# A change to a kernel

A Trainium2 kernel in raw Bass. Each change is traced through the code before it is run; then its result is given, and at the end why.

## The inputs

From the reference program:

~~~python
D_MODEL = 1024
BATCH = 1
SEQ = 1024
DEPTH = 1
CHUNK = 64
EPS = 1e-6
D_MIX = D_MODEL
CONV_K = 4
SSD_HEADS = 8
SSD_HEAD_DIM = 64
SSD_DIM = SSD_HEADS * SSD_HEAD_DIM
SSD_GROUPS = 2
SSD_STATE = 128
SSD_CONV_DIM = SSD_DIM + 2 * SSD_GROUPS * SSD_STATE
ATT_HEADS = 4
ATT_KV_HEADS = 2
ATT_HEAD_DIM = 64
ATT_DIM = ATT_HEADS * ATT_HEAD_DIM
ATT_KV_DIM = ATT_KV_HEADS * ATT_HEAD_DIM
WINDOW = 128
WIN_CHUNKS = WINDOW // CHUNK
GDN_HEADS = 4
GDN_HEAD_K = 64
GDN_HEAD_V = 64
GDN_KDIM = GDN_HEADS * GDN_HEAD_K
GDN_DIM = GDN_HEADS * GDN_HEAD_V
GDN_CONV_DIM = 2 * GDN_KDIM + GDN_DIM
FF = ((8 * D_MODEL // 3 + 255) // 256) * 256
IN_SIZES = (ATT_DIM, ATT_KV_DIM, ATT_KV_DIM,
            SSD_DIM, SSD_CONV_DIM, SSD_HEADS,
            GDN_CONV_DIM, GDN_DIM, GDN_HEADS, GDN_HEADS)
IN_COLS = sum(IN_SIZES)
GRID_W = 64
HEAD_DIM = 64
N_Q_HEADS = 8
N_KV_HEADS = 2
GQA_GROUP = N_Q_HEADS // N_KV_HEADS
ATTN_WIDTH = N_Q_HEADS * HEAD_DIM
Q_BLOCK = 128
CHUNK_2 = 128
def setup_inputs(seed=0):
    out = dict(first_inputs(seed))
    for name, value in second_inputs(seed + 1).items():
        if name != "x":
            out[name + "_2"] = value
    return out
def setup_inputs(seed=0):
    import zlib
    import numpy as np
    out = dict(_drawn_inputs(seed))
    spreads = {}
    factors = {'attn_sinks': 64.0,
     'ssd_conv_b': 5.304,
     'gdn_dt_bias': 33.688,
     'gdn_norm_w': 3.557,
     'norm_gain_2': 3.81,
     'q_gain_2': 8.0,
     'k_gain_2': 8.0,
     'ln_v_gain_2': 8.0,
     'ln_v_bias_2': 33.575,
     'b_spatial_2': 8.0,
     'b_merge_2': 8.0,
     'gdn_A_log': 8.0}
    for name, (base, spread) in spreads.items():
        noise = np.random.default_rng([zlib.crc32(name.encode()), seed]).standard_normal(out[name].shape)
        drawn = base * np.exp(spread * noise) if base else spread * noise
        out[name] = __import__('jax').numpy.asarray(drawn.astype(out[name].dtype))
    for name, factor in factors.items():
        out[name] = (out[name] * factor).astype(out[name].dtype)
    return out
~~~

## The kernel

This version passes the check below. Parts that the changes do not touch are left out, as marked.

~~~python
from contextlib import ExitStack
from itertools import islice
import numpy as np
import concourse.bass as bass
from concourse import mybir
F32 = mybir.dt.float32
F32R = mybir.dt.float32r
BF16 = mybir.dt.bfloat16
I32 = mybir.dt.int32
ALU = mybir.AluOpType
ACT = mybir.ActivationFunctionType
AX = mybir.AxisListType.X
P = 128
T = 1024
NT = T // P
D = 1024
KD = D // P
FF = 2816
NF = FF // P
EPS = 1e-6
NEG = -1e30
SWDGE_RING = 1024
SBUF_BASE = SWDGE_RING + 128
O_AQ, O_AK, O_AV, O_SZ, O_XBC, O_DT, O_QKV, O_GZ, O_B = 0, 256, 384, 512, 1024, 2048, 2056, 2824, 3080
O2_Q, O2_K, O2_V, O2_GA, O2_U, O2_VI, O2_GB, O2_M = 0, 512, 640, 768, 1280, 1792, 2304, 2816
def consts_of_shapes():
# ... lines 27 to 40 left out
    inv = (10000.0 ** (-np.arange(0, 32, 2, dtype=np.float32) / 32)).astype(np.float32)
# ... lines 42 to 44 left out
    st = np.stack([-sin, sin], 2).reshape(T, 64)
    two = [np.tile(m, (1, 2)).reshape(NT, P, 2 * 64).transpose(1, 0, 2).reshape(P, NT * P) for m in (ct, st)]
    return np.ascontiguousarray(c1), np.ascontiguousarray(np.concatenate(two, 1).astype(np.float32))
C_ID, C_UP, C_BLK, C_B32, C_LV, C_NEG, C_ALI = 0, 128, 256, 384, 512, 768, 896
C_END = C_ALI + 4 * 256
def weight_units():
    ws, units = [], []
    def add(name, kt, row, pieces, kinds):
        ws.append((name, kt, row, pieces))
        per = (1024 // kt) // P
        assert len(kinds) == per
        for s, kind in enumerate(kinds):
            units.append(dict(w=len(ws) - 1, kt=kt, sub=s, kind=kind, last=s == per - 1))
# ... lines 58 to 75 left out
    def gate(f):
        add("ffn_w_gate", 8, 0, [(128 * f, 128)], [("gate", f)])
    def up(f):
        add("ffn_w_up", 8, 0, [(128 * f, 128)], [("up", f)])
# ... lines 80 to 109 left out
NORMED = (3, 6, 7)
def ffn_groups():
    return [(f, min(4, NF - f)) for f in range(0, NF, 4)]
def schedule(units):
    by = {u["kind"]: n for n, u in enumerate(units)}
    s, late, begun = [], [], set()
    def begin(kds, before, between):
        begun.update(kds)
        s.extend(before + [("half", (by[kd], 0)) for kd in kds] + between + [("half", (by[kd], 1)) for kd in kds])
    def run(kinds, after=lambda kd: []):
        for kd in kinds:
            if kd not in begun:
                s.append(("unit", by[kd]))
            s.extend([x for d, x in late if d <= 0])
            late[:] = [(d - 1, x) for d, x in late if d > 0] + list(after(kd))
    def flush():
        s.extend([it for _, it in sorted(late, key=lambda x: x[0])])
        late.clear()
    s.append(("cols", 0))
    begin([("conv", 0), ("conv", 1)], [("norm", (0, 0))], [("norm", (0, 1))])
    run([("conv", j) for j in range(14)], lambda kd: [(0, ("convT", kd[1]))] if kd[1] not in (6, 7) else [])
    run([("sm", 0)], lambda kd: [(0, ("smT", 0)), (1, ("prep", 0)), (2, ("acs", 0))])
    run([("z", j) for j in range(6)], lambda kd: [(0, ("zT", kd[1]))])
    run([("aq", 0), ("aq", 1), ("ak", 0)])
    run([("av", 0)], lambda kd: [(0, ("avT", 0))])
    flush()
    s += [("pa", 0), ("pa", 1), ("rk", 0)]
    for c in range(NT):
        s += [("rk", c + 1)] * (c + 1 < NT) + [("rj", c)] + [("pa", c + 2)] * (c + 2 < NT)
    steps = iter(range(31))
    s += [("sa", 0), ("as", 0), ("sg", 0)]
    for c in range(NT):
        more = c + 1 < NT
        s += [("yo", c)] + [("sa", c + 1)] * more + [("ap", c)] + [("inv", n) for n in islice(steps, 3 * (c > 0))]
        s += [("yd", c)] + [("as", c + 1)] * more + [("st", c), ("ao", c)] + [("inv", n) for n in islice(steps, 3 * (c > 0))]
        s += [("sg", c + 1)] * more + [("sn", c // 4)] * (c % 4 == 3)
    assert next(steps, None) is None
    def chunk(c):
        return [("gx", c), ("ly", (c, 5)), ("lx", (c, 5)), ("ly", (c, 6)), ("lx", (c, 6)), ("uw", c)] if c < NT else []
    s += [("gi", 0)] + chunk(0) + chunk(1)[:2]
    for c in range(NT):
        ahead = chunk(c + 1)[2:]
        s += [("r1", c)] + ahead[:2] + [("r2", c)] + ahead[2:] + chunk(c + 2)[:2]
        s += [("gn", n) for n in range(len(NORMED) - 1) if NORMED[n] == c]
    begin([("wo", 0), ("wo", 1)], [("mx", 0)], [("gn", len(NORMED) - 1), ("mx", 1), ("load", 0)])
    run([("wo", j) for j in range(8)], lambda kd: [(0, ("woT", kd[1]))])
    flush()
    begin([("gate", 0), ("up", 0)], [("resid", (0, 0)), ("norm", (1, 0)), ("resid", (0, 1))], [("norm", (1, 1))])
    s.append(("load", 5))
    run([u["kind"] for u in units if u["kind"][0] in ("gate", "up", "down")],
        lambda kd: [(0, ("downT", kd[1][1]))] if kd[0] == "down" and kd[1][0] == len(ffn_groups()) - 1 else [])
# ... lines 161 to 168 left out
    def scores(n):
        return [("a2s", n)] if n < 2 * pairs else []
    def exps(n):
        return [("a2e", n)] if n < 2 * pairs else []
# ... lines 173 to 196 left out
def products_of(item):
    kind, a = item
    made = {"sa": ["bc0", "bc1"], "rk": ["kT", "qT"], "rj": ["kq0", "kq1"]}
    if kind in made:
        return made[kind]
    if kind == "lx":
        return ["x", "t"] if a[1] == 5 else ["t"]
    return list(range({"cols": 1, "norm": 8, "mx": 8, "smT": 1, "acs": 1, "convT": 2, "zT": 2, "avT": 2, "woT": 2,
                       "downT": 2, "q2T": 2, "q2B": 4, "v2T": 2, "viT": 2, "ln": 2, "a2x": 1, "a2v": 0 if kind != "a2v" or a[1] else 1, "a2o": 1,
                       "a2t": 1, "sp": 1, "wo2T": 2, "ly": 1, "uw": 1, "pa": 1, "sg": 1, "yo": 1, "yd": 1, "st": 1, "r1": 1, "r2": 1,
                       "as": 2, "ap": 2, "ao": 1}.get(kind, 0)))
def build_program(nc, a, out):
# ... lines 209 to 212 left out
    assert [x[1] if x[0] == "unit" else x[1][0] for x in sched if x[0] == "unit" or x[0] == "half" and x[1][1]] \
        == list(range(len(units)))
    prod, n = {}, 0
    for it in sched:
# ... lines 217 to 220 left out
    for it in sched:
# ... lines 222 to 228 left out
    z_dram = nc.dram_tensor("z_spill", [T, 768], F32).ap()
    x2_dram = nc.dram_tensor("x2_spill", [T, D], F32).ap()
    a_blocks = nc.dram_tensor("a_blocks", [NT, 4, 4, 32, 32], F32).ap()
    x_blocks = nc.dram_tensor("x_blocks", [2, P, 1024], F32).ap()
    ctx = ExitStack()
    with ctx:
        def sem(name):
            return ctx.enter_context(nc.semaphore(name))
        def sbuf(name, shape, kb, dt=F32):
            return nc.alloc_sbuf_tensor_at(name, [P] + list(shape), dt, offset=SBUF_BASE + int(kb * 1024), align_bytes=8)
# ... lines 239 to 250 left out
        alog = sbuf("alog", [12], 106.5625)
        dskip = sbuf("dskip", [8], 106.625)
        sinkb = sbuf("sinkb", [4], 106.6875)
        ss = sbuf("ss", [NT], 106.75)
# ... lines 255 to 266 left out
        BC = sbuf("BC", [4, T], 108)
        xs = sbuf("xs", [NT, 512], 124)
        Bt = sbuf("Bt", [NT, 256], 140)
        qkv = sbuf("qkv", [NT, 768], 148)
        aqT = sbuf("aqT", [2, T], 172)
# ... lines 272 to 275 left out
        eacs = sbuf("eacs", [NT, 12], 194.25)
        dts = sbuf("dts", [NT, 16], 194.625)
        beta = sbuf("beta", [NT, 4], 195.125)
        bge = sbuf("bge", [NT, 4], 195.25)
# ... lines 280 to 288 left out
        atts = sbuf("atts", [NT, 256], 203.5)
        amx = sbuf("amx", [4], 221.5)
        anm = sbuf("anm", [4], 221.5625)
        ads = sbuf("ads", [4], 221.625)
        asum = sbuf("asum", [4], 221.6875)
        aden = sbuf("aden", [4], 221.75)
        SQ = [sbuf(f"SQ{c}", [4, 2, P], 4 * c) for c in range(NT)]
        qT = sbuf("qT", [NT, 2, P], 32)
        cd = sbuf("cd", [NT, 12], 220.75)
        ed = sbuf("ed", [NT, 12], 222)
        cdc = sbuf("cdc", [NT, 2], 221.125)
        nss_s = sbuf("nss_s", [NT, 2], 222.375)
        nrs_s = sbuf("nrs_s", [NT, 2], 222.4375)
        nss_g = sbuf("nss_g", [NT, 4], 222.5)
        nrs_g = sbuf("nrs_g", [NT, 4], 222.625)
        ded = sbuf("ded", [NT, 8], 220.5)
        Eg = [sbuf(f"Eg{i}", [4, P], 48 + 2 * i) for i in range(2)]
        kTp = [sbuf(f"kTp{i}", [4, P], 52 + 2 * i) for i in range(2)]
        kk = [sbuf(f"kk{i}", [2, P], 56 + i) for i in range(2)]
        kb = [sbuf(f"kb{i}", [256], 58 + i) for i in range(2)]
        E = [sbuf(f"E{i}", [8, P], 40 + 4 * i) for i in range(2)]
        xc = [sbuf(f"xc{i}", [512], 48 + 4 * i) for i in range(2)]
        xd = [sbuf(f"xd{i}", [512], 50 + 4 * i) for i in range(2)]
        AB = sbuf("AB", [32, 32], 56)
        Sst = sbuf("Sst", [512], 60)
        mixs = [sbuf(f"mixs{i}", [512], 212.5 + 2 * i) for i in range(2)]
        zs = [sbuf(f"zs{i}", [512], 216.5 + 2 * i) for i in range(2)]
        X = [sbuf(f"X{i}", [4, P], 172 + 6 * i) for i in range(2)]
        XT = [sbuf(f"XT{i}", [4, P], 174 + 6 * i) for i in range(2)]
        Y = [sbuf(f"Y{i}", [4, P], 176 + 6 * i) for i in range(2)]
        uw = [sbuf(f"uw{i}", [512], 184 + 2 * i) for i in range(2)]
        kbv = [sbuf(f"kbv{i}", [3, 256], 40 + 4 * i) for i in range(2)]
        zg = sbuf("zg", [NT, 256], 195.5)
        vn = sbuf("vn", [256], 62)
        Sbd = sbuf("Sbd", [2, P], 63)
        o1 = sbuf("o1", [256], 211.5)
        tS = sbuf("tS", [2, P], 211.5)
        gsq = sbuf("gsq", [64], 221.1875)
# ... lines 327 to 331 left out
        accT = sbuf("accT", [KD, T], 172)
        sg = [sbuf(f"sg{i}", [T], 204 + 4 * i) for i in range(2)]
        ft = sbuf("ft", [T], 212)
        fo = [sbuf(f"fo{i}", [NT, 2, 512], 32 * i)[:, :, 1, :] for i in range(2)]
# ... lines 336 to 352 left out
        PT = [[sbuf(f"PT{i}_{k}", [512], 196 + 4 * i + 2 * k, F32R) for k in range(2)] for i in range(4)]
# ... lines 354 to 374 left out
        G = [ctx.enter_context(nc.psum_tensor(f"gemm{i}", [P, T], F32)) for i in range(2)]
        S = [ctx.enter_context(nc.psum_tensor(f"side{i}", [P, 512], F32)) for i in range(4)]
        con_loaded, rest_loaded, small_loaded = sem("con_loaded"), sem("rest_loaded"), sem("small_loaded")
        x_loaded = [sem(f"x_loaded{i}") for i in range(NT)]
        raw_loaded = [sem(f"raw_loaded{i}") for i in range(4)]
        w_split = sem("w_split")
        pool_hi = sem("pool_hi")
        gemm_done = [sem(f"gemm_done{i}") for i in range(2)]
        gemm_read = [sem(f"gemm_read{i}") for i in range(2)]
        side_done = [sem(f"side_done{i}") for i in range(4)]
        side_read = [sem(f"side_read{i}") for i in range(4)]
        act_step, dve_step = sem("act_step"), sem("dve_step")
        N = {k: sem(k) for k in (
            "init_done", "ss_ready", "diag_ready", "hi_ready", "conv_acc", "conv_act", "sm_abs", "sm_exp", "inv_done", "x_exp",
            "sm_arg", "beta_ready", "da_ready", "eacs_ready", "prep_done", "att_max", "att_exp", "rec_kb",
            "rec_vn", "rec_S", "mix_ssd", "mix_gdn", "gated", "sq_gdn", "kbv_ready", "resid_done", "f_hi", "f_lo", "rope_done", "gb_used",
            "mean_done", "ln_done", "a2_max", "split_hi", "split_lo", "y_done", "yT_hi", "yT_lo", "final_done",
            "ga_gated", "pt_used", "fold_ready", "tok_sq", "kx_ready", "ed_ready", "ded_ready", "o_summed", "sq_ssd",
            "ssd_rs", "gdn_rs", "pool_step", "sq_part", "rs_ready")}
        z_out = [sem(f"z_out{i}") for i in range(2)]
        z_in = [sem(f"z_in{i}") for i in range(2)]
        zg_in, a_out, a_in, x_out, x_in = (sem(x) for x in ("zg_in", "a_out", "a_in", "x_out", "x_in"))
        res_loaded, x2_out, gain_loaded, rope_loaded, ln_loaded, x2_in, out_stored = (
            sem(x) for x in ("res_loaded", "x2_out", "gain_loaded", "rope_loaded", "ln_loaded", "x2_in",
                             "out_stored"))
        first_after = unit_of["vi", 0]
        def wide(n):
            return n if n < first_after else n + NT * 8
        def scores_number(h):
            return first_after + h
        def gemm_product(eng, n):
            eng.wait_ge(gemm_done[n % 2], wide(n) // 2 + 1)
        def gemm_consumed(eng, n):
            eng.wait_ge(gemm_read[n % 2], wide(n) // 2 + 1)
        def scores_product(eng, h):
            w = scores_number(h)
            eng.wait_ge(gemm_done[w % 2], w // 2 + 1)
            return G[w % 2]
        def scores_consumed(eng, h):
            w = scores_number(h)
            eng.wait_ge(gemm_read[w % 2], w // 2 + 1)
        def side_product(eng, key):
            p = prod[key]
            eng.wait_ge(side_done[p % 4], p // 4 + 1)
            return S[p % 4]
        def side_consumed(eng, key):
            p = prod[key]
            eng.wait_ge(side_read[p % 4], p // 4 + 1)
        class Steps:
            def __init__(self, eng, own):
                self.eng, self.own, self.count = eng, own, {}
            def __call__(self, ins, name=None):
                s = N[name] if name else self.own
                self.count[name] = self.count.get(name, 0) + 1
                ins.then_inc(s, 1)
                self.eng.wait_ge(s, self.count[name])
            def frees(self, ins, key):
                p = prod[key]
                ins.then_inc(side_read[p % 4], 1)
                self.eng.wait_ge(side_read[p % 4], p // 4 + 1)
            def frees_gemm(self, ins, n):
                ins.then_inc(gemm_read[n % 2], 1)
                self.eng.wait_ge(gemm_read[n % 2], wide(n) // 2 + 1)
            def frees_scores(self, ins, h):
                w = scores_number(h)
                ins.then_inc(gemm_read[w % 2], 1)
                self.eng.wait_ge(gemm_read[w % 2], w // 2 + 1)
        block = ctx.enter_context(nc.Block())
        def hslice(c):
            return slice(c * P, (c + 1) * P)
        def widen(ap, n):
            return ap.unsqueeze(2).to_broadcast([P, ap.shape[1], n])
        def h64(x):
            return x.rearrange("p (h d) -> p h d", d=64)
        def four(b):
            return b[:].rearrange("p (h n) -> p h n", h=4)
        def mix_gain(k):
            c = None if k < 2 else 102 + k if k < 6 else 108
            return None if c is None else cols[:, c:c + 1]
        def over(ap, m):
            return ap.unsqueeze(1).to_broadcast([P, m, ap.shape[1]])
        def stage_of(kd):
            m = stage_uses[kd][0]
            bufs = {"conv": cacc, "sm": cacc, "z": cacc, "av": cacc, "wo": ost, "wo2": fst}.get(kd[0], st2)
            return m, bufs[m % 2]
        def stage_free(eng, m):
            r = stage_reader.get(m - 2)
            if r is not None and (r, 0) in prod:
                p = prod[r, 1 if (r, 1) in prod else 0]
                eng.wait_ge(side_done[p % 4], p // 4 + 1)
# ... lines 465 to 483 left out
        Xb, btmp = (raw[(rec_weight + i) % 4][:].rearrange("p (i n) -> p i n", i=32) for i in range(2))
        def bcast(ap, n):
            return bass.AP(ap.tensor, ap.offset, [[0, P], [1, n]])
        @block.sync
        def _(sp):
            def load_weights(w):
                name, kt, row, pieces = ws[w]
                if w >= 4:
                    sp.wait_ge(w_split, w - 3)
                src = a[name].rearrange("(k p) n -> p k n", p=P)
                dst = raw[w % 4][:].rearrange("p (k n) -> p k n", k=kt)
                o = 0
                for c0, width in pieces:
                    sp.dma_start(dst[:, :, o:o + width], src[:, row:row + kt, c0:c0 + width]).then_inc(raw_loaded[w % 4], 16)
                    o += width
            def load_z(c):
                if c >= 2:
                    sp.wait_ge(N["gated"], c - 1)
                else:
                    sp.wait_ge(z_out[0], 16 * 6)
                    sp.wait_ge(z_out[1], 16 * 6)
                    sp.wait_ge(N["init_done"], 1)
                sp.dma_start(zs[c % 2][:], z_dram[hslice(c), 0:512]).then_inc(z_in[c % 2], 16)
            def load_x(tiles):
                for c in tiles:
                    sp.dma_start(xin[:, c, :], a["x"][hslice(c), :]).then_inc(x_loaded[c], 16)
# ... lines 510 to 529 left out
            sp.dma_start(alog[:, 8:12], bcast(a["gdn_A_log"], 4)).then_inc(small_loaded, 16)
            sp.dma_start(dskip[:], bcast(a["ssd_D"], 8)).then_inc(small_loaded, 16)
            s = a["attn_sinks"]
            for p in range(2):
                sp.dma_start(sinkb[:, 2 * p:2 * p + 2], bass.AP(s.tensor, s.offset + p, [[0, P], [2, 2]]), allow_slow_non_contiguous=True).then_inc(small_loaded, 16)
            sp.dma_start(con[:, P:], a["con1"][:, P:]).then_inc(rest_loaded, 16)
            for w in range(2, len(ws)):
                if w == rec_weight:
                    load_z(0)
                    load_z(1)
                    for c in range(NT):
                        side_consumed(sp, (("rj", c), "kq1"))
                        for b in range(4):
                            r = slice(32 * b, 32 * b + 32)
                            sp.dma_start(a_blocks[c, :, b].rearrange("h j i -> j h i"), SQ[c][r, :, 0, r]).then_inc(a_out, 16)
                    sp.wait_ge(a_out, 16 * 4 * NT)
                    sp.dma_start(AB[:], a_blocks.rearrange("c h b j i -> (c h b) j i")).then_inc(a_in, 16)
                    for c in range(2, 6):
                        load_z(c)
                    sp.wait_ge(N["inv_done"], 1)
                    sp.dma_start(x_blocks[0], Xb.rearrange("p i n -> p (i n)")).then_inc(x_out, 16)
                    sp.dma_start(x_blocks[1], AB[:].rearrange("p i n -> p (i n)")).then_inc(x_out, 16)
                    sp.wait_ge(x_out, 32)
                    for i in range(2):
                        src = x_blocks[i].rearrange("(g b) (i n) -> (b i) g n", b=4, i=32)
                        dst = qkv[:, :, P * i:P * i + P].rearrange("p c (h n) -> p c h n", h=4)
                        for c in range(NT):
                            sp.dma_start(dst[:, c], src[:, 4 * c:4 * c + 4, :]).then_inc(x_in, 16)
                    load_z(6)
                    load_z(7)
                    side_consumed(sp, (("ao", NT - 1), 0))
                    sp.dma_start(zg[:], z_dram[:, 512:768].rearrange("(c p) n -> p c n", p=P)).then_inc(zg_in, 16)
                load_weights(w)
            sp.wait_ge(out_stored, 16 * NT)
        @block.gpsimd
        def _(pool):
            step = Steps(pool, N["pool_step"])
            gp = nc.gpsimd
            pieces_so_far = [0] * 4
            def split(w):
                pieces_so_far[w % 4] += len(ws[w][3])
                pool.wait_ge(raw_loaded[w % 4], 16 * pieces_so_far[w % 4])
                if w >= 2:
                    gemm_product(pool, last_unit_of[w - 2])
                gp.tensor_scalar(whi[w % 2][:], raw[w % 4][:], 1.0, 0.0, ALU.mult, ALU.add).then_inc(pool_hi, 1)
                pool.wait_ge(pool_hi, w + 1)
                gp.tensor_tensor(wlo[w % 2][:], raw[w % 4][:], whi[w % 2][:], ALU.subtract).then_inc(w_split, 1)
                pool.wait_ge(w_split, w + 1)
            split(0)
            split(1)
            for it in sched:
# ... lines 581 to 585 left out
                elif kind == "pa":
                    c, z = j, j % 2
                    if c == 0:
                        pool.wait_ge(N["init_done"], 1)
                        pool.wait_ge(N["eacs_ready"], 1)
                        for q in range(14):
                            if q not in (6, 7):
                                for h in range(2):
                                    side_consumed(pool, (("convT", q), h))
                        step(gp.tensor_tensor(bge[:], beta[:], eacs[:, :, 8:12], ALU.mult))
                    if c >= 2:
                        side_product(pool, (("rk", c - 2), "kT"))
                    step(gp.tensor_tensor(h64(kb[z][:]), h64(qkv[:, c, 256:512]), widen(beta[:, c, :], 64), ALU.mult), "rec_kb")
                elif kind == "sa":
                    c, z = j, j % 2
                    if c == 0:
                        side_consumed(pool, (("rj", NT - 1), "kq1"))
                    if c >= 2:
                        side_product(pool, (("st", c - 2), 0))
                    pool.wait_ge(N["ded_ready"], c + 1)
                    step(gp.tensor_tensor(h64(xc[z][:]), h64(xs[:, c, :]), widen(ded[:, c, :], 64), ALU.mult), "kx_ready")
                elif kind == "st":
                    c, z = j, j % 2
                    step(gp.tensor_tensor(h64(xd[z][:]), h64(xs[:, c, :]), widen(dskip[:], 64), ALU.mult))
                    side_consumed(pool, (("yd", c), 0))
                    step(gp.tensor_tensor(xs[:, c, :], xd[z][:], mixs[z][:], ALU.add))
                    pool.wait_ge(z_in[z], 16 * (c // 2 + 1))
                    step(gp.tensor_tensor(xs[:, c, :], xs[:, c, :], zs[z][:], ALU.mult), "gated")
                elif kind == "gx":
                    c, z = j, j % 2
                    if c == 0:
                        side_consumed(pool, (("yd", NT - 1), 0))
                    if c >= 2:
                        side_product(pool, (("r2", c - 2), 0))
                    k_, v_ = h64(qkv[:, c, 256:512]), h64(qkv[:, c, 512:768])
                    step(gp.tensor_tensor(h64(kbv[z][:, 0, :]), v_, widen(beta[:, c, :], 64), ALU.mult))
                    step(gp.tensor_tensor(h64(kbv[z][:, 1, :]), k_, widen(bge[:, c, :], 64), ALU.mult))
                    step(gp.tensor_tensor(h64(kbv[z][:, 2, :]), k_, widen(ed[:, c, 8:12], 64), ALU.mult), "kbv_ready")
                elif kind == "gn":
                    pool.wait_ge(N["gdn_rs"], j + 1)
                    pool.wait_ge(zg_in, 16)
                    for c in range(NORMED[j - 1] + 1 if j else 0, NORMED[j] + 1):
                        o = h64(qkv[:, c, 0:256])
                        step(gp.tensor_tensor(o, o, widen(nrs_g[:, c, :], 64), ALU.mult))
                        step(gp.tensor_tensor(qkv[:, c, 0:256], qkv[:, c, 0:256], zg[:, c, :], ALU.mult), "mix_gdn")
        @block.tensor
        def _(pe):
            mm, tr = nc.tensor.matmul, nc.tensor.transpose
            def bank(key):
                p = prod[key]
                if p >= 4:
                    pe.wait_ge(side_read[p % 4], p // 4)
                return S[p % 4]
            def done(last, key):
                last.then_inc(side_done[prod[key] % 4], 1)
            def unit(n, halves=(0, 1)):
# ... lines 642 to 653 left out
                lo = wlo[w % 2][:].rearrange("p (k n) -> p k n", k=kt)
                m = slice(u["sub"] * P, u["sub"] * P + P)
                for hf in halves:
                    t = slice(hf * 512, hf * 512 + 512)
                    o = G[n % 2][:, t]
                    for k in range(kt):
                        if kd in act_ready:
                            side_consumed(pe, (act_ready[kd](hf), k))
                        if kd == ("wo2", 0) and hf == 0:
                            pe.wait_ge(N["yT_lo"], k + 1)
                        mm(o, hi[:, k, m], act[0][:, k, t], start=k == 0, stop=False)
                        mm(o, hi[:, k, m], act[1][:, k, t], start=False, stop=False)
                        last = mm(o, lo[:, k, m], act[0][:, k, t], start=False, stop=k == kt - 1)
                if 1 in halves:
                    last.then_inc(gemm_done[n % 2], 1)
            def transposed(it, blocks):
                for h in range(2):
                    b = bank((it, h))
                    for i, x in enumerate(blocks(h)):
                        last = tr(b[:, hslice(i)], x, ident)
                    done(last, (it, h))
            for it in sched:
# ... lines 676 to 771 left out
                elif kind == "sg":
                    b = bank((it, 0))
                    for g in range(2):
                        last = mm(b[:, hslice(g)], BC[:, g, hslice(j)], BC[:, 2 + g, hslice(j)], start=True, stop=True)
                    done(last, (it, 0))
                elif kind in ("rk", "rj"):
                    c, z = j, j % 2
                    for key in products_of(it):
# ... lines 780 to 789 left out
                        elif key[:2] == "kq":
# ... lines 791 to 794 left out
                            for h in range(2):
                                mm(b[:, h * 256:h * 256 + P], kTp[z][:, 2 * p + h, :], kk[z][:, p, :], start=True, stop=True)
                                last = mm(b[:, h * 256 + P:h * 256 + 256], kTp[z][:, 2 * p + h, :], qT[:, c, p, :], start=True, stop=True)
                        done(last, (it, key))
                elif kind == "ly":
# ... lines 800 to 806 left out
                    for h in range(4):
                        last = mm(b[:, hslice(h)], SQ[c][:, h, 0, :], X[z][:, h, :], start=True, stop=True)
                    done(last, (it, 0))
                elif kind == "lx":
# ... lines 811 to 815 left out
                    for key in products_of(it):
                        b = bank((it, key))
                        for h in range(4):
                            l, r = (XT, Y) if key == "x" else (Y, XT)
                            last = mm(b[:, hslice(h)], l[z][:, h, :], r[z][:, h, :], start=True, stop=True)
                        done(last, (it, key))
                elif kind in ("uw", "yo", "yd", "st", "r1", "r2"):
                    c, z = j, j % 2
                    b = bank((it, 0))
                    if kind == "yo":
                        if c > 0:
                            side_consumed(pe, (("st", c - 1), 0))
                        for g in range(2):
                            last = mm(b[:, g * 256:g * 256 + 256], BC[:, 2 + g, hslice(c)], Sst[:, g * 256:g * 256 + 256],
                                      start=True, stop=True)
                    elif kind == "yd":
                        side_consumed(pe, (("sg", c), 0))
                        for h in range(8):
                            last = mm(b[:, h * 64:h * 64 + 64], E[z][:, h, :], xs[:, c, h * 64:h * 64 + 64], start=True, stop=True)
                    elif kind == "st":
                        pe.wait_ge(N["kx_ready"], c + 1)
                        for g in range(2):
                            last = mm(b[:, g * 256:g * 256 + 256], Bt[:, c, hslice(g)], xc[z][:, g * 256:g * 256 + 256],
                                      start=True, stop=True)
                    elif kind == "uw":
                        side_consumed(pe, (("lx", (c, 6)), "t"))
                        pe.wait_ge(N["kbv_ready"], c + 1)
                        for h in range(4):
                            mm(b[:, h * 64:h * 64 + 64], XT[z][:, h, :], kbv[z][:, 0, h * 64:h * 64 + 64], start=True, stop=True)
                        for h in range(4):
                            r = 64 * (h % 2)
                            last = mm(b[r:r + 64, 256 + (h // 2) * P:256 + (h // 2) * P + P], kbv[z][:, 1, h * 64:h * 64 + 64],
                                      XT[z][:, h, :], start=True, stop=True)
                    elif kind == "r1":
                        side_consumed(pe, (("uw", c), 0))
                        if c > 0:
                            pe.wait_ge(N["rec_S"], c)
                        for p in range(2):
                            mm(b[:, hslice(p)], uw[z][:, 256 + p * P:256 + (p + 1) * P], Sbd[:, p, :], start=True, stop=True)
                        for p in range(2):
                            last = mm(b[:, hslice(2 + p)], qT[:, c, p, :], Sbd[:, p, :], start=True, stop=True)
                    elif kind == "r2":
                        pe.wait_ge(N["rec_vn"], c + 1)
                        for h in range(4):
                            mm(b[:, h * 64:h * 64 + 64], SQ[c][:, h, 1, :], vn[:, h * 64:h * 64 + 64], start=True, stop=True)
                        for p in range(2):
                            last = mm(b[:, hslice(2 + p)], kbv[z][:, 2, hslice(p)], vn[:, hslice(p)], start=True, stop=True)
                    done(last, (it, 0))
                elif kind == "downT":
# ... lines 865 to 876 left out
                elif kind == "a2s":
# ... lines 878 to 884 left out
                    for s in range(2):
                        t = slice(s * 512, s * 512 + 512)
                        for part in range(2):
                            last = mm(G[w % 2][:, t], qp[:, h, hslice(c)], kp[:, h // 4, part, t], start=part == 0, stop=part == 1)
                    last.then_inc(gemm_done[w % 2], 1)
                elif kind == "a2x":
# ... lines 891 to 898 left out
                elif kind == "a2v":
# ... lines 900 to 910 left out
                    if q < 3:
                        last.then_inc(N["pt_used"], 1)
                    else:
                        done(last, key)
                elif kind == "a2o":
                    side_consumed(pe, (("a2v", (j, 0)), 0))
                    if j == 0:
                        pe.wait_ge(N["fold_ready"], 1)
                    b = bank((it, 0))
                    for i in range(2):
# ... lines 921 to 939 left out
        def _(act):
            step = Steps(act, act_step)
            af = nc.scalar.activation
            def tokens_copied(it, hf):
                b = side_product(act, (it, hf))
                if it[0] == "zT" and it[1] > 0:
                    act.wait_ge(z_out[hf], 16 * it[1])
                step.frees(af(tok_dest(it, hf), b[:].rearrange("p (c n) -> p c n", c=4), ACT.Copy), (it, hf))
            def z_store(it, hf):
                j = it[1]
                dst = z_dram[hf * 512:hf * 512 + 512, hslice(j)].rearrange("(c p) n -> p c n", p=P)
                act.dma_start(dst, zst[:, hf]).then_inc(z_out[hf], 16)
            def squares_of_blocks(it, blocks, by_half):
                for h in range(2):
                    by_half(h)
                    for i in range(4):
                        step(af(sqp[:], blocks(h, i), ACT.Square, accum_out=ssp[:, 4 * h + i, it[1]:it[1] + 1]), "sq_part")
            def squares(src, scratch, tiles, ready=lambda c: None):
                for c in tiles:
                    ready(c)
                    ins = af(scratch, src[:, c, :], ACT.Square, accum_out=ss[:, c:c + 1])
                    step(ins, "ss_ready" if c == tiles[-1] else None)
# ... lines 962 to 1020 left out
            for it in sched:
# ... lines 1022 to 1111 left out
                elif kind == "r2":
                    act.wait_ge(N["o_summed"], j + 1)
                    for h in range(4):
                        step(af(gsq[:], qkv[:, j, 64 * h:64 * h + 64], ACT.Square, accum_out=nss_g[:, j, h:h + 1]), "sq_gdn" if h == 3 else None)
# ... lines 1116 to 1189 left out
                elif kind == "a2x":
                    m, q = j
                    if m > 0 and q < 3:
                        act.wait_ge(N["pt_used"], 3 * (m - 1) + q + 1)
                    elif m > 0:
                        side_product(act, (("a2v", (m - 1, 0)), 0))
# ... lines 1196 to 1203 left out
                elif kind in ("split4", "splity"):
                    for k in range(8):
                        if kind == "split4":
                            if k == 0:
                                act.wait_ge(N["ga_gated"], 4)
                                act.wait_ge(N["gb_used"], 4)
                            step(af((atT if k < 4 else gmT)[0][:, k % 4, :], (aoT if k < 4 else uT)[:, k % 4, :], ACT.Copy), "split_hi")
# ... lines 1211 to 1223 left out
        def _(dve):
# ... lines 1225 to 1228 left out
            def sums_ready():
                ss_count[0] += 1
                dve.wait_ge(N["ss_ready"], ss_count[0])
            def rsqrt(dst, src, scale, name=None):
                x, t = nv[:, 0:src.shape[1]], nt_[:, 0:src.shape[1]]
                step(v.tensor_scalar(x, src, scale, EPS, ALU.mult, ALU.add))
                step(v.tensor_scalar(dst.bitcast(I32), x.bitcast(I32), -0.5, float(0x5F3759DF), ALU.mult, ALU.add))
                step(v.tensor_scalar(x, x, -0.5, None, ALU.mult))
                for i in range(3):
                    step(v.tensor_tensor(t, x, dst, ALU.mult))
                    step(v.tensor_tensor(t, t, dst, ALU.mult))
                    step(v.scalar_tensor_tensor(out=dst, in0=t, scalar=1.5, in1=dst, op0=ALU.add, op1=ALU.mult),
                         name if i == 2 else None)
            def low(dst, b, hi, key=None, gain=None):
                hi_count[0] += 1
                dve.wait_ge(N["hi_ready"], hi_count[0])
                if gain is None:
                    ins = v.tensor_tensor(dst, b, hi, ALU.subtract)
                else:
                    ins = v.scalar_tensor_tensor(out=dst, in0=b, scalar=gain, in1=hi, op0=ALU.mult, op1=ALU.subtract)
                step.frees(ins, key)
            def final_gain(j):
                dve.wait_ge(N["sq_part"], 128 + 8 * j + 8)
                step(v.tensor_tensor(ob[:, :, hslice(j)], ob[:, :, hslice(j)], over(fgb[:, hslice(j)], NT), ALU.mult))
# ... lines 1253 to 1276 left out
                        step(v.tensor_tensor(aoT[:, 0, :], aoT[:, 0, :], gaT0[:], ALU.mult), "ga_gated")
                    gemm_consumed(dve, n)
                    step(v.tensor_tensor(aoT[:, j, :], aoT[:, j, :], gaT[:, j - 1, :], ALU.mult), "ga_gated")
# ... lines 1280 to 1297 left out
            for it in sched:
# ... lines 1299 to 1369 left out
                elif kind in tok_items:
# ... lines 1371 to 1374 left out
                    if kind == "q2T":
# ... lines 1376 to 1381 left out
                        elif j == 0:
# ... lines 1383 to 1387 left out
                            for x in range(2):
                                for b2 in range(2):
                                    d = sg_[:, :, b2, x, :]
                                    step(v.tensor_tensor(d, d, over(gx[:, b2, 1 - x, :], 16), ALU.mult))
                        dve.wait_ge(N["tok_sq"], (j + 1) % 5 + 1)
                        step(v.reduce_sum(rr[:, 0:16], rp2[:].rearrange("p c (h d) -> p (c h) d", d=64), axis=AX))
                        rsqrt(rr[:, 16:32], rr[:, 0:16], 1.0 / 64)
# ... lines 1395 to 1406 left out
                elif kind == "prep":
# ... lines 1408 to 1416 left out
                    for c in range(NT):
                        q = qkv[:, c, 0:512].rearrange("p (h d) -> p h d", d=64)
                        step(v.tensor_tensor(q, q, widen(r[:, c, :], 64), ALU.mult))
                    step(v.memset(akT[:], 0.0))
                    step(v.memset(av[:, 0, :], 0.0), "prep_done")
                elif kind == "as":
                    c = j
                    if c > 0:
                        side_product(dve, (("ap", c - 1), 1))
                    for p in range(2):
                        b = side_product(dve, (it, p))
# ... lines 1428 to 1437 left out
                    step(v.tensor_tensor(ads[:], sinkb[:], amx[:], ALU.subtract), "att_max")
                elif kind == "ap":
                    dve.wait_ge(N["att_exp"], j + 1)
                    step(v.tensor_tensor(aden[:], asum[:], ads[:], ALU.add))
                    step(v.reciprocal(aden[:], aden[:]))
                    b = side_product(dve, (it, 1))
                    step.frees(v.tensor_copy(apT[:, 2:4], b[:].rearrange("p (i s n) -> p i s n", i=2, s=2)), (it, 1))
                elif kind == "ao":
                    b = side_product(dve, (it, 0))
                    for p in range(2):
                        o = atts[:, j, :].rearrange("p (k q d) -> p q k d", k=2, q=2)[:, p]
                        s = b[:, 0:256].rearrange("p (k q d) -> p q k d", k=2, q=2)[:, p]
                        ins = v.tensor_tensor(o, s, widen(aden[:, 2 * p:2 * p + 2], 64), ALU.mult)
                        if p == 0:
                            step(ins)
                        else:
                            step.frees(ins, (it, 0))
                elif kind == "pa":
                    if j == 0:
# ... lines 1457 to 1463 left out
                        step(v.tensor_copy(negb[:], con[:, C_NEG:C_NEG + P]))
                        step(v.memset(Sst[:], 0.0), "init_done")
                elif kind == "rk":
                    b = side_product(dve, (it, "qT"))
                    step.frees(v.tensor_copy(qT[:, j], b[:, 0:256].rearrange("p (a n) -> p a n", a=2)), (it, "qT"))
                elif kind == "rj":
                    c, z = j, j % 2
                    dve.wait_ge(N["ed_ready"], c + 1)
                    for p in range(2):
                        b = side_product(dve, (it, f"kq{p}"))
                        e = Eg[z][:, 2 * p:2 * p + 2, :].unsqueeze(2).to_broadcast([P, 2, 2, P])
                        step.frees(v.tensor_tensor(SQ[c][:, 2 * p:2 * p + 2], b[:].rearrange("p (h a n) -> p h a n", h=2, a=2), e, ALU.mult), (it, f"kq{p}"))
                elif kind == "sg":
                    z = j % 2
                    dve.wait_ge(N["ed_ready"], NT + j + 1)
                    step(v.tensor_tensor(ded[:, j, :], ed[:, j, 0:8], dts[:, j, 0:8], ALU.mult), "ded_ready")
                    b = side_product(dve, (it, 0))
                    for h in range(8):
                        g = slice(h // 4 * P, h // 4 * P + P)
                        ins = v.scalar_tensor_tensor(out=E[z][:, h, :], in0=E[z][:, h, :], scalar=dts[:, j, h:h + 1], in1=b[:, g],
                                                     op0=ALU.mult, op1=ALU.mult)
                        if h < 7:
                            step(ins)
                        else:
                            step.frees(ins, (it, 0))
                elif kind == "inv":
                    if j == 0:
                        dve.wait_ge(w_split, rec_weight - 2)
                        step(v.memset(Xb, 0.0))
                        step(v.memset(Xb.rearrange("p i n -> p (i n)")[:, 0:1024:33], 1.0))
                        dve.wait_ge(a_in, 16)
                    n, m = 31 - j, j + 1
                    t = btmp[:, 0:n, 0:m]
                    step(v.tensor_tensor(t, AB[:, j, m:32].unsqueeze(2).to_broadcast([P, n, m]),
                                         Xb[:, j, 0:m].unsqueeze(1).to_broadcast([P, n, m]), ALU.mult))
                    step(v.tensor_tensor(Xb[:, m:32, 0:m], Xb[:, m:32, 0:m], t, ALU.subtract))
                    if j == 30:
                        step(v.tensor_copy(AB[:], Xb.rearrange("p i n -> p n i")), "inv_done")
                elif kind == "sn":
                    dve.wait_ge(N["sq_ssd"], 4 * j + 4)
                    t = slice(4 * j, 4 * j + 4)
                    rsqrt(nrs_s[:, t].rearrange("p c g -> p (c g)"), nss_s[:, t].rearrange("p c g -> p (c g)"), 1.0 / 256, "ssd_rs")
                elif kind == "gi":
                    for r in range(2):
                        rows_ = slice(64 * r, 64 * r + 64)
                        step(v.tensor_copy(cdc[rows_], cd[rows_, :, 8:12].rearrange("p c (a b) -> p c a b", b=2)[:, :, :, r]))
                    dve.wait_ge(x_in, 16 * 2 * NT)
# ... lines 1511 to 1518 left out
                elif kind == "gn":
                    dve.wait_ge(N["sq_gdn"], NORMED[j] + 1)
                    t = slice(NORMED[j - 1] + 1 if j else 0, NORMED[j] + 1)
                    rsqrt(nrs_g[:, t].rearrange("p c h -> p (c h)"), nss_g[:, t].rearrange("p c h -> p (c h)"), 1.0 / 64, "gdn_rs")
                elif kind == "ly":
                    c, lv = j
                    b = side_product(dve, (it, 0))
                    step.frees(v.tensor_tensor(Y[c % 2][:], four(b), over(con[:, C_LV + (lv - 5) * P:C_LV + (lv - 4) * P], 4), ALU.mult), (it, 0))
                elif kind == "lx":
                    c, lv = j
# ... lines 1529 to 1535 left out
                elif kind == "r1":
# ... lines 1537 to 1539 left out
                    step(v.tensor_tensor(vn[:], uw[z][:, 0:256], b[:, 0:256], ALU.subtract), "rec_vn")
                    step.frees(v.tensor_tensor(h64(o1[:]), h64(b[:, 256:512]), widen(eacs[:, c, 8:12], 64), ALU.mult), (it, 0))
                elif kind == "r2":
                    c = j
                    b = side_product(dve, (it, 0))
                    step(v.tensor_tensor(qkv[:, c, 0:256], o1[:], b[:, 0:256], ALU.add), "o_summed")
                    step.frees(v.tensor_tensor(tS[:], b[:, 256:512].rearrange("p (a n) -> p a n", a=2), over(blk, 2), ALU.mult), (it, 0))
                    for p in range(2):
                        step(v.scalar_tensor_tensor(out=Sbd[:, p, :], in0=Sbd[:, p, :], scalar=cdc[:, c, p:p + 1], in1=tS[:, p, :],
                                                    op0=ALU.mult, op1=ALU.add), "rec_S" if p else None)
                elif kind == "yo":
# ... lines 1551 to 1553 left out
                    if c >= 2:
                        dve.wait_ge(N["sq_ssd"], c - 1)
                    b = side_product(dve, (it, 0))
                    step.frees(v.tensor_tensor(h64(mixs[z][:]), h64(b[:]), widen(eacs[:, c, 0:8], 64), ALU.mult), (it, 0))
# ... lines 1558 to 1598 left out
                            step(v.tensor_copy(fold[r, 64 * k:64 * k + 64], ident[r, r]), "fold_ready" if h and k else None)
# ... lines 1600 to 1657 left out
def kernel(**inputs):
# ... lines 1659 to 1662 left out
    for name, value in inputs.items():
        v = np.ascontiguousarray(value)
        arrays[f"in_{name}"] = v
        ap = nc.dram_tensor(f"in_{name}", v.shape, mybir.dt.from_np(v.dtype), kind="ExternalInput").ap()
        aps[name] = ap[0] if name != "final_gain_2" else ap
    for name, v in zip(("con1", "con2"), consts_of_shapes()):
        arrays[name] = v
        aps[name] = nc.dram_tensor(name, v.shape, F32, kind="ExternalInput").ap()
    out = nc.dram_tensor("out", (1, T, D), F32, kind="ExternalOutput").ap()
# ... lines 1672 to 1675 left out
~~~

## The check

Each version is built for the chip and then run in the instruction-level simulator with its race detector on. The run must end, and the outputs must be finite and agree with the reference within bounds. A version can fail by a data race, a semaphore race, a deadlock, NaN or inf, wrong values, a read of memory that it has not written, or a refusal by the build. The simulator fills memory that was never written with NaN and refuses most reads of bytes that still belong to an earlier tile.

## Change 1, to the kernel above

~~~diff
--- before.py
+++ after.py
@@ -137,12 +137,12 @@
     for c in range(NT):
         s += [("rk", c + 1)] * (c + 1 < NT) + [("rj", c)] + [("pa", c + 2)] * (c + 2 < NT)
     steps = iter(range(31))
-    s += [("sa", 0), ("as", 0), ("sg", 0)]
+    s += [("sa", 0), ("as", 0), ("sg", 0), ("sa", 1), ("yo", 0)]
     for c in range(NT):
         more = c + 1 < NT
-        s += [("yo", c)] + [("sa", c + 1)] * more + [("ap", c)] + [("inv", n) for n in islice(steps, 3 * (c > 0))]
-        s += [("yd", c)] + [("as", c + 1)] * more + [("st", c), ("ao", c)] + [("inv", n) for n in islice(steps, 3 * (c > 0))]
-        s += [("sg", c + 1)] * more + [("sn", c // 4)] * (c % 4 == 3)
+        s += [("yd", c), ("ap", c), ("st", c)] + [("sg", c + 1), ("as", c + 1)] * more + [("ao", c)]
+        s += [("yo", c + 1)] * more + [("sa", c + 2)] * (c + 2 < NT) + [("inv", n) for n in islice(steps, 6 * (c > 0))]
+        s += [("sn", c // 4)] * (c % 4 == 3)
     assert next(steps, None) is None
     def chunk(c):
         return [("gx", c), ("ly", (c, 5)), ("lx", (c, 5)), ("ly", (c, 6)), ("lx", (c, 6)), ("uw", c)] if c < NT else []
@@ -301,14 +301,12 @@
         nrs_s = sbuf("nrs_s", [NT, 2], 222.4375)
         nss_g = sbuf("nss_g", [NT, 4], 222.5)
         nrs_g = sbuf("nrs_g", [NT, 4], 222.625)
-        ded = sbuf("ded", [NT, 8], 220.5)
         Eg = [sbuf(f"Eg{i}", [4, P], 48 + 2 * i) for i in range(2)]
         kTp = [sbuf(f"kTp{i}", [4, P], 52 + 2 * i) for i in range(2)]
         kk = [sbuf(f"kk{i}", [2, P], 56 + i) for i in range(2)]
         kb = [sbuf(f"kb{i}", [256], 58 + i) for i in range(2)]
         E = [sbuf(f"E{i}", [8, P], 40 + 4 * i) for i in range(2)]
-        xc = [sbuf(f"xc{i}", [512], 48 + 4 * i) for i in range(2)]
-        xd = [sbuf(f"xd{i}", [512], 50 + 4 * i) for i in range(2)]
+        xc = [sbuf(f"xc{i}", [2, 512], 48 + 4 * i) for i in range(2)]
         AB = sbuf("AB", [32, 32], 56)
         Sst = sbuf("Sst", [512], 60)
         mixs = [sbuf(f"mixs{i}", [512], 212.5 + 2 * i) for i in range(2)]
@@ -389,7 +387,7 @@
             "sm_arg", "beta_ready", "da_ready", "eacs_ready", "prep_done", "att_max", "att_exp", "rec_kb",
             "rec_vn", "rec_S", "mix_ssd", "mix_gdn", "gated", "sq_gdn", "kbv_ready", "resid_done", "f_hi", "f_lo", "rope_done", "gb_used",
             "mean_done", "ln_done", "a2_max", "split_hi", "split_lo", "y_done", "yT_hi", "yT_lo", "final_done",
-            "ga_gated", "pt_used", "fold_ready", "tok_sq", "kx_ready", "ed_ready", "ded_ready", "o_summed", "sq_ssd",
+            "ga_gated", "pt_used", "fold_ready", "tok_sq", "kx_ready", "ed_ready", "o_summed", "sq_ssd",
             "ssd_rs", "gdn_rs", "pool_step", "sq_part", "rs_ready")}
         z_out = [sem(f"z_out{i}") for i in range(2)]
         z_in = [sem(f"z_in{i}") for i in range(2)]
@@ -544,7 +542,7 @@
                             sp.dma_start(a_blocks[c, :, b].rearrange("h j i -> j h i"), SQ[c][r, :, 0, r]).then_inc(a_out, 16)
                     sp.wait_ge(a_out, 16 * 4 * NT)
                     sp.dma_start(AB[:], a_blocks.rearrange("c h b j i -> (c h b) j i")).then_inc(a_in, 16)
-                    for c in range(2, 6):
+                    for c in range(2, NT):
                         load_z(c)
                     sp.wait_ge(N["inv_done"], 1)
                     sp.dma_start(x_blocks[0], Xb.rearrange("p i n -> p (i n)")).then_inc(x_out, 16)
@@ -555,8 +553,6 @@
                         dst = qkv[:, :, P * i:P * i + P].rearrange("p c (h n) -> p c h n", h=4)
                         for c in range(NT):
                             sp.dma_start(dst[:, c], src[:, 4 * c:4 * c + 4, :]).then_inc(x_in, 16)
-                    load_z(6)
-                    load_z(7)
                     side_consumed(sp, (("ao", NT - 1), 0))
                     sp.dma_start(zg[:], z_dram[:, 512:768].rearrange("(c p) n -> p c n", p=P)).then_inc(zg_in, 16)
                 load_weights(w)
@@ -602,13 +598,14 @@
                         side_consumed(pool, (("rj", NT - 1), "kq1"))
                     if c >= 2:
                         side_product(pool, (("st", c - 2), 0))
-                    pool.wait_ge(N["ded_ready"], c + 1)
-                    step(gp.tensor_tensor(h64(xc[z][:]), h64(xs[:, c, :]), widen(ded[:, c, :], 64), ALU.mult), "kx_ready")
+                    step(gp.tensor_tensor(h64(xc[z][:, 0]), h64(xs[:, c, :]), widen(dts[:, c, 0:8], 64), ALU.mult))
+                    pool.wait_ge(N["ed_ready"], NT + c + 1)
+                    step(gp.tensor_tensor(h64(xc[z][:, 1]), h64(xc[z][:, 0]), widen(ed[:, c, 0:8], 64), ALU.mult), "kx_ready")
                 elif kind == "st":
                     c, z = j, j % 2
-                    step(gp.tensor_tensor(h64(xd[z][:]), h64(xs[:, c, :]), widen(dskip[:], 64), ALU.mult))
+                    step(gp.tensor_tensor(h64(xs[:, c, :]), h64(xs[:, c, :]), widen(dskip[:], 64), ALU.mult))
                     side_consumed(pool, (("yd", c), 0))
-                    step(gp.tensor_tensor(xs[:, c, :], xd[z][:], mixs[z][:], ALU.add))
+                    step(gp.tensor_tensor(xs[:, c, :], xs[:, c, :], mixs[z][:], ALU.add))
                     pool.wait_ge(z_in[z], 16 * (c // 2 + 1))
                     step(gp.tensor_tensor(xs[:, c, :], xs[:, c, :], zs[z][:], ALU.mult), "gated")
                 elif kind == "gx":
@@ -830,12 +827,12 @@
                                       start=True, stop=True)
                     elif kind == "yd":
                         side_consumed(pe, (("sg", c), 0))
+                        pe.wait_ge(N["kx_ready"], c + 1)
                         for h in range(8):
-                            last = mm(b[:, h * 64:h * 64 + 64], E[z][:, h, :], xs[:, c, h * 64:h * 64 + 64], start=True, stop=True)
+                            last = mm(b[:, h * 64:h * 64 + 64], E[z][:, h, :], xc[z][:, 0, h * 64:h * 64 + 64], start=True, stop=True)
                     elif kind == "st":
-                        pe.wait_ge(N["kx_ready"], c + 1)
                         for g in range(2):
-                            last = mm(b[:, g * 256:g * 256 + 256], Bt[:, c, hslice(g)], xc[z][:, g * 256:g * 256 + 256],
+                            last = mm(b[:, g * 256:g * 256 + 256], Bt[:, c, hslice(g)], xc[z][:, 1, g * 256:g * 256 + 256],
                                       start=True, stop=True)
                     elif kind == "uw":
                         side_consumed(pe, (("lx", (c, 6)), "t"))
@@ -1476,16 +1473,9 @@
                 elif kind == "sg":
                     z = j % 2
                     dve.wait_ge(N["ed_ready"], NT + j + 1)
-                    step(v.tensor_tensor(ded[:, j, :], ed[:, j, 0:8], dts[:, j, 0:8], ALU.mult), "ded_ready")
                     b = side_product(dve, (it, 0))
-                    for h in range(8):
-                        g = slice(h // 4 * P, h // 4 * P + P)
-                        ins = v.scalar_tensor_tensor(out=E[z][:, h, :], in0=E[z][:, h, :], scalar=dts[:, j, h:h + 1], in1=b[:, g],
-                                                     op0=ALU.mult, op1=ALU.mult)
-                        if h < 7:
-                            step(ins)
-                        else:
-                            step.frees(ins, (it, 0))
+                    step(v.tensor_tensor(E[z][:, 0:4, :], E[z][:, 0:4, :], over(b[:, 0:P], 4), ALU.mult))
+                    step.frees(v.tensor_tensor(E[z][:, 4:8, :], E[z][:, 4:8, :], over(b[:, P:2 * P], 4), ALU.mult), (it, 0))
                 elif kind == "inv":
                     if j == 0:
                         dve.wait_ge(w_split, rec_weight - 2)
~~~

### Trace

1. Hunks in the diff's order.
   - `schedule`: prefix gains `("sa", 1), ("yo", 0)`. Each trip becomes yd(c), ap(c), st(c), sg(c+1), as(c+1), ao(c), yo(c+1), sa(c+2), up to 6 inv, sn.
   - SBUF: `ded` and `xd` go; `xc[i]` becomes `[2, 512]` at 48 + 4i.
   - Semaphore `ded_ready` goes.
   - SP: `load_z(6)` and `load_z(7)` move ahead of the `inv_done` wait.
   - Pool `sa`: writes xs·dts, then that times ed. Pool `st`: works in place in xs.
   - PE: `yd` reads `xc[z][:, 0]` and takes the `kx_ready` wait; `st` reads `xc[z][:, 1]`.
   - DVE `sg`: no ded; two broadcast products replace eight scalar ones.

2. Step count. `islice(steps, 6 * (c > 0))` takes 0 at c=0, 6 at each of c=1..5 (30), 1 at c=6 and none at c=7. That is 31, so the assert holds and j=30 raises `inv_done` at c=6. With `more` and `c + 2 < NT`, each sa, as, sg and yo appears once for 0..7.

3. Space for xc. 2·512·4 = 4096 bytes: xc0 covers 48..52 and xc1 covers 52..56, exactly the bytes of the old xc and xd. E ends at 48 and AB starts at 56. Earlier owners are Eg (48..52) and kTp (52..56). Is a kTp or Eg read still open at sa(0)? Pool runs `side_consumed(pool, (("rj", NT - 1), "kq1"))` first; DVE frees that product after its last Eg read, and the product itself follows every PE read of kTp. Closed for both slots.

4. Reuse of xc. Trip c=2 writes xc0 while PE yd(0) and st(0) were its readers. Pool waits `side_product(pool, (("st", c - 2), 0))`. PE issues yd(0) before st(0), and the Trainium skill's TensorE page states that matmuls complete in program order, so the st completion covers both. sa(7) against yd(5) and st(5) is the same.

5. First reads of xc. PE yd(c) waits `kx_ready >= c + 1`. Pool's first product uses `pool_step` and is waited on; only the second product increments `kx_ready`. At count 1 both halves of xc0 are written. st(0) follows yd(0) on PE, so dropping its own wait loses nothing. At c=7 the count is 8, from sa(7), which sits in trip 5.

6. Does Pool have dts and ed? ed: `pool.wait_ge(N["ed_ready"], NT + c + 1)` is the same count DVE used before reading `ed[:, j, 0:8]`. dts: the wait through `ded_ready` is gone from the first product. Pool had waited `eacs_ready` at pa(0). The writers of dts and eacs are in left-out lines; by the semaphore names da is made from dts and eacs from da, and `beta`, from the same small columns, is read after that same wait. No printed line writes dts later. This is supported but not fully printed.

7. In-place st. `xs[:, c, :]` is overwritten before yd(c) is consumed. Is PE reading it? yd now reads xc only. Its other reader, sa(c) on Pool, was waited to completion earlier. The mixs addition still follows `side_consumed(pool, (("yd", c), 0))`, and `gated` still follows the z product. Values: D·x + mixs, then times z, unchanged.

8. Arithmetic. Formerly E[s,h,t]·dts[s,h]·b, contracted over partition s with xs[s]. Now E·b is contracted with xs·dts, the same sum. The state update had xs·(ed·dts) and has (xs·dts)·ed. Group selection h//4 becomes heads 0:4 with `b[:, 0:P]` and 4:8 with `b[:, P:2 * P]`. `over` gives [128, 4, 128], matching E's slice. Each DVE instruction has one PSUM input; Pool operands are all in SBUF. The last product frees the bank, after the first was waited on.

9. E reuse. ACT writes E for sa(c+2), whose bc products now follow yd(c) on PE. Any ACT write that needs its bc product therefore follows yd(c)'s reads. DVE sg(c) waits `ed_ready` NT+c+1 as before; sg(1) is in trip 0, after sa(1). The ACT lines are left out, but the moved order places sa(c+2) after its old reader.

10. Attention state. The order ap(c), as(c+1), ao(c) is the old relative order. DVE writes aden at ap(0); as(1) writes ads and others but not aden; ao(0) reads aden. as(c+1) still waits ap(c)'s second product before its own work. PE ao(c) precedes ap(c+1), so apT is not overwritten early.

11. SSD state. PE yo(1) waits `side_consumed(pe, (("st", c - 1), 0))`, and st(0) precedes it in the list. yo(c) precedes st(c) on PE, so Sst is read before DVE updates it. mixs: yo(2), now in trip 1, waits `sq_ssd >= 1`; chunk 0's gating comes from st(0) in trip 0. yo(7) in trip 6 waits for 6, chunk 5. The ACT squares are in left-out lines, but each needed chunk is two behind.

12. Could banks deadlock? Trip 0's products are yd, ap0, ap1, st, sg, as0, as1, ao, yo, bc0, bc1. The fifth (sg) needs yd freed by DVE, which needs yo(0) and yd(0). as0 and as1 need ap0 and ap1 freed, using `att_exp` 1 from as(0). bc0 needs as0 freed, which DVE does in as(1), already issued. yd(1) waits `kx_ready` 2, made by sa(1) in the prefix. Pool sa(2) stands after st(0) and waits `ed_ready` NT+3, from ACT sa(2), whose bc products need only earlier items. The printed dependencies point backwards in the list; trip 3 repeats this.

13. SP move. `load_z(7)` waits `gated >= 6`, st(5). Does that depend on `inv_done` or `x_in`? st(5) needs yd(5) and z_in for chunk 5; load_z(5) needs gated 4. `a_in` is issued before load_z(2), so DVE inv 0 in trip 1 is not held. `inv_done` is waited only afterwards, and `x_in` is needed first at gi. zs slot 1 is reused after st(5) gated. Each z_in increment of a slot is issued after the previous one was consumed, so no count is ambiguous.

14. Later owners. gx(0) overwrites part of 40..48 after yd(7) is consumed, as before. xc's bytes are outside kbv, and this change gives the bytes freed by ded to no new tensor.

15. Weighing. No fault follows from the printed lines. The riskiest new access is Pool's early read of dts, covered by `pool.wait_ge(N["eacs_ready"], 1)` as far as the chain shows; the next is the reuse of xc slot 0, closed by the wait on st(c-2). The left-out ACT branches hold the remaining doubt. The forecast is that the version passes.

Verdict before the run: it passes the check (chance of passing: 84 in 100).

### Result

The version passed the check.

## Why change 1 passed

A near version deadlocked:

~~~text
DeadlockException: Deadlock detected!
simulate(): machine quiescent with 13 timeline(s) still parked — deadlock:
  Core 0: ACT waits for PL, PL waits for SP, SP waits for DVE, DVE waits for ACT.
  Core 0: ACT is stuck at I-14701 (Activation, kernel.py:1104): gated (Sem153) is 6 and must be >= 7. PL I-967 (TensorTensor, kernel.py:612) would add 1, but PL is stuck at it; 1 more instruction would add to it.
  Core 0: PL is stuck at I-967 (TensorTensor, kernel.py:612): z_in0 (Sem185) is 48 and must be >= 64. SP I-400 (DMACopy, kernel.py:504) would add 16, but comes 18 instructions after I-380, where SP is stuck.
[cut]
~~~

From that version to this one:

~~~diff
--- before.py
+++ after.py
@@ -142,5 +142,5 @@
         more = c + 1 < NT
         s += [("yd", c), ("ap", c), ("st", c)] + [("sg", c + 1), ("as", c + 1)] * more + [("ao", c)]
-        s += [("yo", c + 1)] * more + [("sa", c + 2)] * (c + 2 < NT) + [("inv", n) for n in islice(steps, 5 * (c > 0))]
+        s += [("yo", c + 1)] * more + [("sa", c + 2)] * (c + 2 < NT) + [("inv", n) for n in islice(steps, 6 * (c > 0))]
         s += [("sn", c // 4)] * (c % 4 == 3)
     assert next(steps, None) is None
@@ -543,5 +543,5 @@
                     sp.wait_ge(a_out, 16 * 4 * NT)
                     sp.dma_start(AB[:], a_blocks.rearrange("c h b j i -> (c h b) j i")).then_inc(a_in, 16)
-                    for c in range(2, 6):
+                    for c in range(2, NT):
                         load_z(c)
                     sp.wait_ge(N["inv_done"], 1)
@@ -554,6 +554,4 @@
                         for c in range(NT):
                             sp.dma_start(dst[:, c], src[:, 4 * c:4 * c + 4, :]).then_inc(x_in, 16)
-                    load_z(6)
-                    load_z(7)
                     side_consumed(sp, (("ao", NT - 1), 0))
                     sp.dma_start(zg[:], z_dram[:, 512:768].rearrange("(c p) n -> p c n", p=P)).then_inc(zg_in, 16)
~~~

The change could most easily break in the gating loop, which runs through SP. Pool's `st` waits `pool.wait_ge(z_in[z], 16 * (c // 2 + 1))`. For chunk 6 that is 64, and z chunks 0, 2 and 4 supply only 48. In the near version `load_z(6)` stands behind `sp.wait_ge(N["inv_done"], 1)`. With five steps a trip, trips 1 to 6 run 30 and the last runs in trip 7, after `ap(7)` on DVE.

The message shows the ring: ACT needs `gated` 7, Pool needs `z_in0` 64, SP waits for DVE, and DVE waits for ACT. DVE's exact wait is cut; likely it is `att_exp` in `ap(7)`, which ACT reaches only after its chunk 6 gating wait.

In this version `for c in range(2, NT):` issues loads 6 and 7 before the `inv_done` wait. `load_z(6)` then needs only `gated` 5 and `load_z(7)` only `gated` 6, both from earlier chunks, so SP leaves the ring. Six steps a trip also bring the last step to trip 6. Either edit alone was not run. The deciding rule comes from the code: an in-order queue must not put a load behind a wait that depends on that load's consumer.

On a chip. No chip run of this version is shown, and a pass in the simulator leaves that open.

The trace in hindsight. The forecast was right. Step 13 decided it: it put `load_z(7)` at `gated >= 6`, found that inversion step 0 is not held, and placed `inv_done` after all the loads. Step 2 correctly put step 30 in trip 6. Neither said that the old load position would close a ring through ACT if the last inversion step came after `ap(7)`, as it does in the near version.

One placement in step 4 is false: the write of xc0 for chunk 2 is `sa(2)`, which the new list issues at the end of trip 0, not in trip 2. Its conclusion stands, because Pool waits for the st(0) product first. Steps 6, 9, 10, 11 and 12 leaned partly on left-out ACT or DVE lines: the dts writer, the E writes, the `as` writes, the squares and the bank frees. The pass settles those doubts for the simulator: no race or stall was reported.

To carry over. When a schedule change moves the step that raises a semaphore, list what the waiting queue issues after that wait, and check that nothing issued there is needed by an engine on the way to that step.
